# Last stage (embedding and its gate): fourth token block merged into the pass of the other three, with some weight columns streamed again unsplit

A Trainium2 kernel in Tile, reviewed for correctness before it was run.

## The reference

~~~python
import jax, jax.numpy as jnp
from jax import lax
import numpy as np
D_MODEL = 2048
BATCH = 1
SEQ = 512
DEPTH = 1
HEAD_DIM = 128
N_Q_HEADS = 8
N_KV_HEADS = 2
Q_GROUP = N_Q_HEADS // N_KV_HEADS
ATTN_W = N_Q_HEADS * HEAD_DIM
KV_W = N_KV_HEADS * HEAD_DIM
Q_BLOCK = 128
ROPE_AXIS_DIM = HEAD_DIM // 2
ROPE_THETA = 10000.0
GRID_W = 64
CONV_W = D_MODEL // 2
CONV_K = 3
OFF_Q = 0
OFF_K = OFF_Q + ATTN_W
OFF_V = OFF_K + KV_W
OFF_CH = OFF_V + KV_W
OFF_CB = OFF_CH + CONV_W
OFF_CC = OFF_CB + CONV_W
OFF_GA = OFF_CC + CONV_W
OFF_GC = OFF_GA + D_MODEL
W_IN = OFF_GC + D_MODEL
PEER_HEADS = 8
PEER_N_KEYS = 128
PEER_N_EXPERTS = PEER_N_KEYS * PEER_N_KEYS
PEER_DK = 256
PEER_HALF = PEER_DK // 2
PEER_TOPK = 16
PEER_CHUNK = 128
PLE_DIM = 256
EPS = 1e-6
kernel_name = 'hybrid_gqa_shortconv_peer_encoder_block'
def rms_norm(x, g):
    xf = x.astype(jnp.float32)
    y = xf * lax.rsqrt(jnp.mean(xf * xf, axis=-1, keepdims=True) + EPS)
    return (y * g.astype(jnp.float32)).astype(x.dtype)
def axial_rope_tables(S):
    rows = S // GRID_W
    row = jnp.repeat(jnp.arange(rows, dtype=jnp.int32), GRID_W, total_repeat_length=S)
    col = jnp.tile(jnp.arange(GRID_W, dtype=jnp.int32), rows)
    inv = ROPE_THETA ** (-jnp.arange(0, ROPE_AXIS_DIM, 2, dtype=jnp.float32) / ROPE_AXIS_DIM)
    ang_r = row.astype(jnp.float32)[:, None] * inv[None, :]
    ang_c = col.astype(jnp.float32)[:, None] * inv[None, :]
    ang = jnp.concatenate([ang_r, ang_r, ang_c, ang_c], axis=-1)
    return jnp.cos(ang), jnp.sin(ang)
def apply_rope(x, cos, sin):
    xf = x.astype(jnp.float32)
    xs = xf.reshape(*x.shape[:-1], 2, 2, ROPE_AXIS_DIM // 2)
    rot = jnp.stack([-xs[..., 1, :], xs[..., 0, :]], axis=-2).reshape(x.shape)
    return (xf * cos[None, :, None, :] + rot * sin[None, :, None, :]).astype(x.dtype)
def block_attention(q, k, v):
    B, S = q.shape[0], q.shape[1]
    nblk = S // Q_BLOCK
    qb = q.reshape(B, nblk, Q_BLOCK, N_KV_HEADS, Q_GROUP, HEAD_DIM).transpose(1, 0, 3, 4, 2, 5)
    kt = k.transpose(0, 2, 1, 3)
    vt = v.transpose(0, 2, 1, 3)
    scale = HEAD_DIM ** -0.5
    def one_block(qblk):
        s = jnp.einsum('bkgqd,bksd->bkgqs', qblk, kt).astype(jnp.float32) * scale
        pr = jax.nn.softmax(s, axis=-1).astype(vt.dtype)
        return jnp.einsum('bkgqs,bksd->bkgqd', pr, vt)
    o = lax.map(one_block, qb)
    return o.transpose(1, 0, 4, 2, 3, 5).reshape(B, S, ATTN_W)
def short_conv(u, w):
    return lax.conv_general_dilated(
        u, w[:, None, :].astype(u.dtype), window_strides=(1,), padding=((1, 1),),
        dimension_numbers=('NWC', 'WIO', 'NWC'), feature_group_count=u.shape[-1])
def peer(h, w_q, sub_keys, u, v):
    B, S, D = h.shape
    T = B * S
    hc = h.reshape(T // PEER_CHUNK, PEER_CHUNK, D)
    def one_chunk(xc):
        q = (xc @ w_q).reshape(PEER_CHUNK, PEER_HEADS, 2, PEER_HALF)
        s = jnp.einsum('thpc,hpnc->thpn', q, sub_keys).astype(jnp.float32)
        sv, si = lax.top_k(s, PEER_TOPK)
        cand = (sv[:, :, 0, :, None] + sv[:, :, 1, None, :]).reshape(PEER_CHUNK, PEER_HEADS, PEER_TOPK * PEER_TOPK)
        cidx = (si[:, :, 0, :, None] * PEER_N_KEYS + si[:, :, 1, None, :]).reshape(PEER_CHUNK, PEER_HEADS, PEER_TOPK * PEER_TOPK)
        tv, tpos = lax.top_k(cand, PEER_TOPK)
        eidx = jnp.take_along_axis(cidx, tpos, axis=-1)
        gate = jax.nn.softmax(tv, axis=-1).astype(xc.dtype)
        a = jnp.einsum('td,thkd->thk', xc, u[eidx])
        hid = jax.nn.gelu(a, approximate=False) * gate
        return jnp.einsum('thk,thkd->td', hid, v[eidx])
    return lax.map(one_chunk, hc).reshape(B, S, D)
def setup_inputs(seed: int = 0) -> dict:
    key = jax.random.key(seed)
    ks = jax.random.split(key, 20)
    f32 = jnp.float32
    nrm = lambda k, shape, s: jax.random.normal(k, shape, f32) * s
    gain = lambda k, shape: 1.0 + 0.05 * jax.random.normal(k, shape, f32)
    return {
        'x': nrm(ks[0], (BATCH, SEQ, D_MODEL), 1.0),
        'p': nrm(ks[1], (DEPTH, BATCH, SEQ, PLE_DIM), 1.0),
        'g_mix': gain(ks[2], (DEPTH, D_MODEL)),
        'w_in': nrm(ks[3], (DEPTH, D_MODEL, W_IN), D_MODEL ** -0.5),
        'g_q': gain(ks[4], (DEPTH, HEAD_DIM)),
        'g_k': gain(ks[5], (DEPTH, HEAD_DIM)),
        'conv_w': nrm(ks[6], (DEPTH, CONV_K, CONV_W), CONV_K ** -0.5),
        'w_attn_out': nrm(ks[7], (DEPTH, ATTN_W, D_MODEL), ATTN_W ** -0.5),
        'w_conv_out': nrm(ks[8], (DEPTH, CONV_W, D_MODEL), CONV_W ** -0.5),
        'w_out': nrm(ks[9], (DEPTH, D_MODEL, D_MODEL), D_MODEL ** -0.5),
        'g_ffn': gain(ks[10], (DEPTH, D_MODEL)),
        'w_peer_q': nrm(ks[11], (DEPTH, D_MODEL, PEER_HEADS * PEER_DK), D_MODEL ** -0.5),
        'peer_sub_keys': nrm(ks[12], (DEPTH, PEER_HEADS, 2, PEER_N_KEYS, PEER_HALF), PEER_HALF ** -0.5),
        'peer_u': nrm(ks[13], (DEPTH, PEER_N_EXPERTS, D_MODEL), D_MODEL ** -0.5),
        'peer_v': nrm(ks[14], (DEPTH, PEER_N_EXPERTS, D_MODEL), PEER_HEADS ** -0.5),
        'g_ple': gain(ks[15], (DEPTH, D_MODEL)),
        'w_ple': nrm(ks[16], (DEPTH, PLE_DIM, D_MODEL), PLE_DIM ** -0.5),
        'w_ple_gate': nrm(ks[17], (DEPTH, D_MODEL, D_MODEL), D_MODEL ** -0.5),
    }
def reference(x, p, g_mix, w_in, g_q, g_k, conv_w, w_attn_out, w_conv_out, w_out,
              g_ffn, w_peer_q, peer_sub_keys, peer_u, peer_v, g_ple, w_ple, w_ple_gate):
    B, S, _ = x.shape
    cos, sin = axial_rope_tables(S)
    for i in range(DEPTH):
        h = rms_norm(x, g_mix[i])
        z = h @ w_in[i]
        q = z[..., OFF_Q:OFF_K].reshape(B, S, N_Q_HEADS, HEAD_DIM)
        k = z[..., OFF_K:OFF_V].reshape(B, S, N_KV_HEADS, HEAD_DIM)
        v = z[..., OFF_V:OFF_CH].reshape(B, S, N_KV_HEADS, HEAD_DIM)
        c_h = z[..., OFF_CH:OFF_CB]
        c_b = z[..., OFF_CB:OFF_CC]
        c_c = z[..., OFF_CC:OFF_GA]
        gate_a = z[..., OFF_GA:OFF_GC]
        gate_c = z[..., OFF_GC:W_IN]
        q = apply_rope(rms_norm(q, g_q[i]), cos, sin)
        k = apply_rope(rms_norm(k, g_k[i]), cos, sin)
        y_attn = block_attention(q, k, v) @ w_attn_out[i]
        y_conv = (c_b * short_conv(c_c * c_h, conv_w[i])) @ w_conv_out[i]
        merged = jax.nn.sigmoid(gate_a) * y_attn + jax.nn.sigmoid(gate_c) * y_conv
        x = x + merged @ w_out[i]
        x = x + peer(rms_norm(x, g_ffn[i]), w_peer_q[i], peer_sub_keys[i], peer_u[i], peer_v[i])
        x = x + (p[i] @ w_ple[i]) * jax.nn.sigmoid(rms_norm(x, g_ple[i]) @ w_ple_gate[i])
    return x
_drawn_inputs = setup_inputs
def setup_inputs(seed=0):
    import zlib
    import numpy as np
    out = dict(_drawn_inputs(seed))
    spreads = {}
    factors = {'g_q': 8.0, 'g_k': 7.56, 'g_ple': 6.606}
    for name, (base, spread) in spreads.items():
        noise = np.random.default_rng([zlib.crc32(name.encode()), seed]).standard_normal(out[name].shape)
        drawn = base * np.exp(spread * noise) if base else spread * noise
        out[name] = __import__('jax').numpy.asarray(drawn.astype(out[name].dtype))
    for name, factor in factors.items():
        out[name] = (out[name] * factor).astype(out[name].dtype)
    return out
~~~

## The kernel before

This version passed the check below.

Parts that the change does not touch are left out, as marked.

~~~python
from contextlib import ExitStack
import numpy as np
import concourse.bass as bass
import concourse.tile as tile
from concourse import mybir
from concourse._compat import with_exitstack
F32 = mybir.dt.float32
F32R = mybir.dt.float32r
BF16 = mybir.dt.bfloat16
I32 = mybir.dt.int32
U32 = mybir.dt.uint32
AF = mybir.ActivationFunctionType
ALU = mybir.AluOpType
AX = mybir.AxisListType
P = 128
D = 2048
S = 512
NB = S // P
KC = D // P
HD = 128
NQ, NKV = 8, 2
ATTN_W = 1024
KV_W = 256
CONV_W = 1024
OFF_CH = ATTN_W + 2 * KV_W
OFF_CB = OFF_CH + CONV_W
OFF_CC = OFF_CB + CONV_W
OFF_GA = OFF_CC + CONV_W
OFF_GC = OFF_GA + D
W_IN = OFF_GC + D
PH = 8
TOPK = 16
PLE = 256
EPS = 1e-6
GRID_W = 64
NE = 16384
KKY = 2
WSG = 1
BGQ = 2.2
WSR = 8
BGA = 1.0
BGE = 0
LA = 24
BGV = 1.5
WSP = 8
WS0 = 4
BGF = 1.6
EV0 = 2
BG0 = 1.2
BGU = 1.33
BGP = 2.3
WSL = 0
BG1 = 2.2
BG2 = 1.5
BGD = 1.7
STEP = 2.45
VB = 7
WSH = 8
LAGC = 8
AHEAD = 3
NACT = 1
NROWS = 4
@with_exitstack
def block_kernel(ctx: ExitStack, tc: tile.TileContext, a, out):
    nc = tc.nc
    ctx.enter_context(tc.manual_schedule())
    def pool(name, bufs=1, **kw):
        return tc.tile_pool(name=name, bufs=bufs, **kw)
    cp = ctx.enter_context(pool("const"))
    wp = ctx.enter_context(pool("wts", side="right"))
    dp = ctx.enter_context(pool("dram", space=bass.MemoryType.DRAM))
    pp = ctx.enter_context(pool("psum", space=bass.MemoryType.PSUM))
    LOW, HIGH = ("b0", "b1", "b2", "b3"), ("b4", "b5", "b6", "b7")
    highs = ExitStack()
    high = [highs.enter_context(pool("psum_high", space=bass.MemoryType.PSUM))]
    every = [LOW + HIGH]
    banks_used = {}
    def bank(name, group=None):
        group = group or every[0]
        i = banks_used[group] = banks_used.get(group, -1) + 1
        tag = group[i % len(group)]
        return (pp if tag in LOW else high[0]).tile([P, 512], F32, name=name, tag=tag, bufs=1)
    class Stream:
        def __init__(self):
            self.items, self.loaded, self.parts, self.halves = [], 0, [], []
            self.used, self.share, self.turn = 0, 0, 0
        def restart(self, share):
            self.__init__()
            self.done, self.share = 0, share
        def add(self, w, k0, kn, n0, nn, raw=False, tile_of=None):
            self.items.append((w, k0, kn, n0, nn, raw, tile_of))
        def load(self, n=4):
            while self.loaded < len(self.items):
                w, k0, kn, n0, nn, raw, tile_of = self.items[self.loaded]
                if self.loaded >= self.used + getattr(tile_of, "depth", n):
                    break
                t = tile_of() if tile_of else wp.tile([P, kn * nn], F32, name="wraw", tag="wraw", bufs=4)
                src = w(k0, kn, n0, nn)
                if len(src.shape) == 4:
                    nc.sync.dma_start(t.rearrange("p (g k n) -> p g k n", g=src.shape[1], n=nn), src)
                else:
                    nc.sync.dma_start(t.rearrange("p (k n) -> p k n", k=kn), src)
                t = t.rearrange("p (k n) -> p k n", k=kn)
                kp = kn if raw else 512 // nn
                first = len(self.parts)
                for k in range(0, kn, kp):
                    self.parts.append((t[:, k:k + kp, :], raw))
                self.halves.append((first, kp, kn))
                self.loaded += 1
        def split(self, upto):
            for i in range(getattr(self, "done", 0), min(upto + 1, len(self.parts))):
                t, raw = self.parts[i]
                if not raw:
                    sh = [P, t.shape[1], t.shape[2]]
                    h = wp.tile(sh, F32R, name="wh", tag="wh", bufs=4)
                    l = wp.tile(sh, F32R, name="wl", tag="wl", bufs=4)
                    nc.scalar.activation(h, t, AF.Copy)
                    self.turn = self.turn % 8 + self.share
                    (nc.gpsimd if self.turn >= 8 else nc.vector).tensor_sub(l, t, h.bitcast(F32))
                    self.parts[i] = ((h, l), raw)
                self.done = i + 1
        def next(self):
            self.load()
            first, kp, kn = self.halves[self.used]
            self.used += 1
            self.load()
            stream = self
            class Piece:
                def __getitem__(self, j):
                    i = first + j // kp
                    stream.split(i + AHEAD)
                    t, raw = stream.parts[i]
# ... lines 133 to 136 left out
    class Ring:
        depth = 4 + 2 * NROWS - 1
        def __init__(self):
            self.i = 0
        def __call__(self):
            i = self.i % (4 + 2 * NROWS)
            self.i += 1
            if i < 4:
                return wp.tile([P, 1024], F32, name="wraw", tag="wraw", bufs=4)
# ... lines 146 to 148 left out
    def laid(name, kn0, nn0, off=0):
        w = a[name]
        def piece(k0, kn, n0, nn):
            j, n = k0 // kn0, kn // kn0
            assert nn == nn0 and (n0 - off) % nn == 0 and n * kn0 == kn and j * kn0 == k0
# ... lines 154 to 164 left out
    w_o, w_pq = laid("w_out", 2, 512), laid("w_peer_q", 4, 256)
    w_pg, w_pl = laid("w_ple_gate", 2, 512), laid("w_ple", 2, 512)
    def cols_f(w, kt, n0, raw=False, tile_of=None):
        for k0 in range(0, kt, 4):
            ws.add(w, k0, 4, n0, 256, raw, tile_of)
    def cols_t(w, kt, n0):
        for k0 in range(0, kt, 2):
            ws.add(w, k0, 2, n0, 512)
    for first in (True, False):
        for n in range(3 if first else 2):
            cols_t(wi, KC, n * 512)
        for c in range(8):
            for off in (OFF_CH, OFF_CC, OFF_CB):
                for k0 in (0, 8):
                    ws.add(wic, k0, 8, off + P * c, P, first, ring if first else None)
        for p_ in range(8):
            r = ring if first else None
            cols_f(wif, KC, OFF_GA + 256 * p_, False, r)
            cols_f(wif, KC, OFF_GC + 256 * p_, False, r)
            cols_f(w_ao, 8, 256 * p_, False, r)
            cols_f(w_co, 8, 256 * p_, False, r)
        for n in range(4):
            cols_t(w_o, KC, n * 512)
        for h in range(PH):
            cols_f(w_pq, KC, 256 * h, first)
    def mm3(ps, ah, al, bh, bl, first, last):
        nc.tensor.matmul(ps, ah, bh, start=first, stop=False)
        nc.tensor.matmul(ps, ah, bl, start=False, stop=False)
        nc.tensor.matmul(ps, al, bh, start=False, stop=last)
    ident = cp.tile([P, P], F32, name="ident")
    nc.gpsimd.memset(ident, 0.0)
    nc.gpsimd.affine_select(out=ident, in_=ident, compare_op=ALU.not_equal, fill=1.0, base=0,
                            pattern=[[-1, P]], channel_multiplier=1)
    def bcast(src, n):
        return bass.AP(tensor=src.tensor, offset=src.offset, ap=[[0, P], [1, n]])
    def rstd_of(ss, n, scale, dst, tmp_pool, nm):
        v = tmp_pool.tile([P, n], F32, name=nm + "v", tag="nt_v")
        r = tmp_pool.tile([P, n], F32, name=nm + "r", tag="nt_r")
        q = tmp_pool.tile([P, n], F32, name=nm + "q", tag="nt_q")
        nc.vector.tensor_scalar(v, ss, scale, EPS, op0=ALU.mult, op1=ALU.add)
        nc.scalar.activation(r, v, AF.Sqrt)
        nc.vector.reciprocal(r, r)
        nc.vector.tensor_mul(q, r, r)
        nc.vector.tensor_mul(q, q, v)
        nc.vector.tensor_scalar(q, q, -0.5, 1.5, op0=ALU.mult, op1=ALU.add)
        nc.vector.tensor_mul(dst, r, q)
    sm = ctx.enter_context(pool("small"))
    def transposed(src, hT, lT, b, nm):
        get = src if callable(src) else lambda q4: src[:, q4 * 512:(q4 + 1) * 512]
        ahead = [get(0), get(1)]
        late = []
        for q4 in range(4):
            s_ = ahead.pop(0)
            ps = bank(nm, LOW + HIGH[:2])
            for j in range(4):
                nc.tensor.transpose(ps[:, j * P:(j + 1) * P], s_[:, j * P:(j + 1) * P], ident)
            if q4 + 2 < 4:
                ahead.append(get(q4 + 2))
            pv = ps.rearrange("p (j t) -> p j t", t=P)
            hs = hT[:, q4 * 4:q4 * 4 + 4, b * P:(b + 1) * P]
            nc.scalar.activation(hs, pv, AF.Copy)
            late.append((lT[:, q4 * 4:q4 * 4 + 4, b * P:(b + 1) * P], pv, hs))
            if q4:
                l, p0_, h0_ = late.pop(0)
                nc.vector.tensor_sub(l, p0_, h0_.bitcast(F32))
        l, p0_, h0_ = late.pop(0)
        nc.vector.tensor_sub(l, p0_, h0_.bitcast(F32))
    def turner(srcs, gain, tile_of, group=None, keep=None):
        scaled = {}
        def scale(q4):
            if q4 < 4:
                cs_ = slice(q4 * 512, (q4 + 1) * 512)
                for i, (x, r, dst, b) in enumerate(srcs):
                    t = scaled[q4, i] = tile_of()
                    nc.vector.scalar_tensor_tensor(t, x[:, cs_], r, gain[:, cs_], op0=ALU.mult, op1=ALU.mult)
                    if keep is not None and i == 0:
                        nc.scalar.activation(keep[:, cs_], t, AF.Copy)
        def turn(q4):
            if q4 < 4:
                pss = []
                def evict():
                    (x, r, dst, b), ps = pss.pop(0)
                    pv = ps.rearrange("p (j t) -> p j t", t=P)
                    d = [y[:, q4 * 4:q4 * 4 + 4, b * P:(b + 1) * P] for y in dst]
                    nc.scalar.activation(d[0], pv, AF.Copy)
                    if len(d) > 1:
                        nc.vector.tensor_sub(d[1], pv, d[0].bitcast(F32))
                banks = group(q4) if callable(group) else group
                for i, src in enumerate(srcs):
                    if banks and len(pss) == len(banks):
                        evict()
                    t = scaled.pop((q4, i))
                    ps = bank("tq", banks)
                    for j in range(4):
                        nc.tensor.transpose(ps[:, j * P:(j + 1) * P], t[:, j * P:(j + 1) * P], ident)
                    pss.append((src, ps))
                scale(q4 + 2)
                while pss:
                    evict()
        scale(0)
        scale(1)
        turn(0)
        return turn
    xv = a["x"][0].rearrange("(b p) d -> b p d", p=P)
    TB = 2 * P
    TR = S - P
    u_t, v_t = a["peer_u"][0], a["peer_v"][0]
    gd = dp.tile([16, P, P, 16], F32, name="gd")
    gad = dp.tile([LA - LAGC, P, TB], F32, name="gad")
    x1d = dp.tile([2, P, D], F32, name="x1d")
    x2d = dp.tile([P, D], F32, name="x2d")
    idxA, gateA, dots, rsA, gp, x2A = {}, {}, {}, {}, [], {}
    def block_tiles(p_, b):
        idxA[b] = p_.tile([P, P], I32, name=f"idx{b}")
        gateA[b] = p_.tile([P, P], F32, name=f"gateA{b}")
        dots[b] = p_.tile([P, P], F32, name=f"dots{b}")
    def rows(nm="rows"):
        return rp.tile([P, D], F32, name=nm, tag="rows", bufs=NROWS)
    tbufs = [4]
    def tmp(shape, dt=F32, nm="t1"):
        return lt.tile([P] + shape, dt, name=nm, tag="t1", bufs=tbufs[0])
    def tA_pair():
        return [lta.tile([P, KC, P], F32R, name="tA" + s, tag="tA" + s) for s in "HL"]
    ssq = sm.tile([P, 4, 4], F32, name="ssq3")
    def square(x, acc):
        junk = sm.tile([P, 512], BF16, name="junk")
        nc.scalar.activation(junk, x, AF.Square, accum_out=acc)
    class Bg:
        def __init__(self):
            self.gens, self.ahead, self.out, self.credit = [], [], 0, 0.0
        def add(self, g):
            self.gens.append(g)
        def fill(self):
            while self.gens:
                s = getattr(self, "held", None) or next(self.gens[0], None)
                self.held = None
                if s is None:
                    self.gens.pop(0)
                elif self.out + s[0] > NROWS:
                    self.held = s
                    return
                else:
                    s[2]()
                    self.ahead.append(s)
                    self.out += s[0]
        def settle(self):
            while self.ahead:
                self.step(False)
        def step(self, fill=True):
            if fill:
                self.fill()
            if not self.ahead:
                return False
            s = self.ahead.pop(0)
            s[3]()
            self.out -= s[0]
            self.credit -= s[1]
            return True
        def __call__(self, us):
            self.credit = min(self.credit + us, 30.0)
            while self.credit > 0 and self.step():
                pass
        def drain(self):
            while self.step():
                pass
    bg = Bg()
    def gather(dst, src, ix):
        nc.gpsimd.indirect_dma_start(out=dst, out_offset=None, in_=src,
                                     in_offset=bass.IndirectOffsetOnAxis(ap=ix, axis=0))
    def u_steps(b, h):
        if b and h == 0:
            g = []
            def issue_h2():
                g.extend([rows("gffn1"), rows("x1")])
                nc.gpsimd.dma_start(g[0], bcast(a["g_ffn"], D))
                nc.gpsimd.dma_start(g[1], x1d[1])
# ... lines 341 to 386 left out
    def w_out(srcs, xts, us):
        nb = len(xts)
        ssn = sm.tile([P, nb, 4], F32, name="ssn", tag="ssn")
# ... lines 390 to 404 left out
        ssr = sm.tile([P, nb], F32, name="ssr", tag="ssr")
        rs1 = sm.tile([P, nb], F32, name="rs1", tag="rs1")
# ... lines 407 to 412 left out
    io16 = cp.tile([P, TOPK], BF16, name="io16")
    nc.gpsimd.iota(io16, pattern=[[1, TOPK]], base=0, channel_multiplier=0,
                   allow_small_or_imprecise_dtypes=True)
    io128 = cp.tile([P, P], F32, name="io128")
# ... lines 417 to 432 left out
    class Sel:
        def __init__(self, nb):
            self.nb = nb
            self.tv = lt.tile([P, nb, PH, TOPK], F32, name="tv", tag="tv")
            self.ij = [lt.tile([P, nb, P], F32, name=f"ij{s}", tag=f"ij{s}") for s in range(2)]
            self.gate = lt.tile([P, nb, P], F32, name="gate", tag="gate")
        def head(self, h, hp):
            nb, tv = self.nb, self.tv
            def t_(shape, dt, n, bufs=1):
                return lt.tile([P, nb] + shape, dt, name=n, tag=n, bufs=bufs)
# ... lines 443 to 452 left out
            z2 = lt.tile([P, nb, 100], F32, name="z2", tag="z")
# ... lines 454 to 485 left out
        def finish(self):
# ... lines 487 to 492 left out
            gs = lt.tile([P, nb * PH], F32, name="gs", tag="gs")
# ... lines 494 to 496 left out
    def scores(h, psA, psB, sel, blk):
        qA = tmp([256], nm="qa")
        nc.scalar.activation(qA, psA[:, :256], AF.Copy)
        hp = lt.tile([P, sel.nb, 2, P], F32, name="hp", tag="hp", bufs=2)
        if psB:
            qB = lt.tile([P, 2, TB], F32, name="qb", tag="h2B", bufs=6)
# ... lines 503 to 530 left out
        bg.add(u_steps(blk, h))
    def peer_q(tA, tB, sel, blk, us, before=None):
        run = []
        def advance():
# ... lines 535 to 573 left out
    hR = [actp.tile([P, KC, TR], F32R, name="hR" + s) for s in "HL"]
# ... lines 575 to 578 left out
    HW_ = P + 2
    x1_0 = fp.tile([P, D], F32, name="x1_0")
    h0 = [fp.tile([P, KC, P], F32R, name="h0" + s) for s in "HL"]
    conv0 = [fp.tile([P, 8, P], F32R, name="conv0" + s) for s in "HL"]
    attn0 = [fp.tile([P, 8, P], F32R, name="attn0" + s) for s in "HL"]
    kT = ap_.tile([P, NKV, S], F32, name="kT")
    vsb = ap_.tile([P, NB, KV_W], F32, name="vsb")
    cosT = ap_.tile([P, NB, HD], F32, name="cosT")
    sinT = ap_.tile([P, NB, HD], F32, name="sinT")
    gqk = ap_.tile([P, 2, HD], F32, name="gqk")
    cwT = ap_.tile([P, 24], F32, name="cwT")
    halo = ap_.tile([P, 8], F32, name="halo")
    def h_of(b):
        return (h0, 0) if b == 0 else (hR, (b - 1) * P)
    def tokens_by_512(blocks, us=0, also=None, group=None):
        pss = [bank("qkv", group) for _ in blocks]
        for kt in range(8):
# ... lines 596 to 605 left out
    with pool("p0", side="right") as p0:
        gmix = p0.tile([P, D], F32, name="gmix")
        xs = [x1_0] + [rows("x0") for _ in range(NB - 1)]
        for b in range(NB):
            if b:
                nc.sync.dma_start(xs[b], xv[b])
            else:
# ... lines 613 to 615 left out
                warm = sm.tile([P, 1], F32, name="warm", tag="rs0", bufs=4)
# ... lines 617 to 626 left out
        crow = p0.tile([24, P], F32, name="crow")
        nc.sync.dma_start(crow, a["conv_w"][0].rearrange("k (c p) -> (k c) p", p=P))
        def rms_x(b):
            sq = p0.tile([P, D], BF16, name="sq0")
            ss = sm.tile([P, 2], F32, name="ss0", bufs=2)
            rs = sm.tile([P, 1], F32, name="rs0", bufs=4)
# ... lines 633 to 639 left out
            return rs
        def scale_x(b, rs, eng):
            hb = rows("hb") if b == 0 else xs[b]
            if b == 0:
# ... lines 644 to 671 left out
    h0f = h0fs.enter_context(pool("h0f", side="right")).tile([P, KC, HW_], F32, name="h0f")
# ... lines 673 to 676 left out
    def norm_rope(qp, x, nb, nh, b0, gi):
        n = nb * nh
        ss = sm.tile([P, n], F32, name="ssq", tag="ssq")
        rs = sm.tile([P, n], F32, name="rsq", tag="rsq")
        xf = x.rearrange("p b h d -> p (b h d)")
        x3 = x.rearrange("p b h d -> p (b h) d")
        r = qp.tile([P, nb, nh, HD], F32, name="rot", tag="t1")
# ... lines 684 to 709 left out
    def att_steps(qT, nq):
        with pool("soft", side="right") as sp:
            PT, prev, avq = {}, [], []
            def finish(h, b, pr):
# ... lines 714 to 716 left out
                if b == 0:
                    PT[h] = sp.tile([P, 4, nq * P], F32, name="PT", bufs=2)
# ... lines 719 to 729 left out
            for h in range(NQ):
                for b in range(nq):
# ... lines 732 to 735 left out
                    mx = sm.tile([P, 1], F32, name="mx", bufs=2)
                    sum_ = sm.tile([P, 1], F32, name="sum", bufs=2)
                    pr = sp.tile([P, S], F32, name="pr", bufs=3)
# ... lines 739 to 751 left out
            yield
    def conv_bank(tiles, x, nt, nm, us):
        ps = bank(nm, conv_banks[0])[:, :nt]
        for k0 in (0, 8):
# ... lines 756 to 765 left out
    def conv_steps(x, nt, out_, us):
        no = out_[0].shape[2]
        with pool("cv") as cv:
            for c in range(8):
                got = []
                yield from conv_bank(got, x, nt, "ch", us)
                u = cv.tile([P, nt], F32, name="chs", bufs=2)
# ... lines 773 to 775 left out
                o = cv.tile([P, no], F32, name="cvo", bufs=2)
# ... lines 777 to 790 left out
                nc.vector.tensor_sub(out_[1][:, c, :], o, out_[0][:, c, :].bitcast(F32))
    def side_by_side(main, other, every, us):
        live = True
        for i, _ in enumerate(main):
# ... lines 795 to 799 left out
    def att0():
        with pool("qk0", side="right") as qp:
            qk = qp.tile([P, 1, NQ, HD], F32, name="qk")
            kk = qp.tile([P, NB, NKV, HD], F32, name="kk")
# ... lines 804 to 821 left out
    qT0 = fp.tile([P, NQ, P], F32, name="qT0")
# ... lines 823 to 873 left out
    gp.append(gps.enter_context(pool("psum_rows", space=bass.MemoryType.PSUM)).tile([P, D], F32, name="gp"))
    tA = [lt.tile([P, KC, P], F32, name="tA", tag="tAH")]
    turn = turner([(x1_0, rs[:, 0:1], tA, 0)], gffn, lambda: lt.tile([P, 512], F32, name="h2T", bufs=3),
# ... lines 877 to 891 left out
    convR = [mp.tile([P, 8, TR], F32R, name="convR" + s) for s in "HL"]
    qts = ExitStack()
    qT = qts.enter_context(pool("qT", side="right")).tile([P, NQ, TR], F32, name="qT")
    def att_rest():
        with pool("qk", side="right") as qp:
            qk = qp.tile([P, NB - 1, NQ, HD], F32, name="qk")
# ... lines 898 to 915 left out
    attnR = [mb.tile([P, NQ, TR], F32R, name="attnR" + s) for s in "HL"]
# ... lines 917 to 921 left out
    mrg = mrs.enter_context(pool("mrg", side="right")).tile([P, KC, TR], F32, name="mrg")
    with pool("mix2") as m2:
        for p_ in range(8):
            sg = {}
            for nm, xh, xl, kt in (("ga", hH, hL, KC), ("gc", hH, hL, KC), ("ya", attnH, attnL, 8),
# ... lines 927 to 937 left out
                for n in range(2):
# ... lines 939 to 942 left out
                    elif nm == "gc":
                        sg["gc", n] = m2.tile([P, TR], F32, name="sgc", bufs=2)
# ... lines 945 to 955 left out
    accB = [ac.tile([P, D], F32, name=f"accB{b}") for b in range(2)]
    block_tiles(ac, 1)
    ring = ac.tile([P, 9, TB], F32, name="ring")
    mns = ExitStack()
    mn = mns.enter_context(pool("main"))
    picks = mn.tile([P, 4, TB], F32, name="picks")
    pickT = [picks[:, i, :] for i in range(4)]
    def tB_pair():
        return [mn.tile([P, KC, TB], F32R, name="tB" + s, tag="tB" + s) for s in "HL"]
    lts = ExitStack()
    lta = lts.enter_context(pool("tA"))
    x1_1 = lta.tile([P, D], F32, name="x1_1")
# ... lines 968 to 981 left out
    keysT = load_keys(lt.tile([P, D], F32, name="keysT", tag="k8"))
# ... lines 983 to 986 left out
    turn = turner([(accB[0], rs[:, 1:2], tB, 0), (accB[1], rs[:, 2:3], tB, 1), (x1_1, rs[:, 0:1], tA, 0)], gffn,
                  lambda: lt.tile([P, 512], F32, name="h2B", tag="h2B", bufs=6))
# ... lines 989 to 994 left out
    def prepare():
# ... lines 996 to 1009 left out
        def one_hots(t0):
            oj = dn.tile([P, 4, P], F32, name="oj", tag="vraw", bufs=4)
            oi = dn.tile([P, 4, P], F32, name="oi", tag="vh" if t0 % 8 else "vl", bufs=VB)
# ... lines 1013 to 1025 left out
        for tg in range(16):
            st = dn.tile([P, P, 16], F32, name="Gst", tag="G", bufs=2)
# ... lines 1028 to 1040 left out
    NCH = NE // P
    LAG = LAGC
    uq, ga, hidp, gt = {}, {}, {}, {}
    uraw, vraw, vspl = {}, {}, {}
    def load_u(c):
        for s in range(2):
            t = wp.tile([P, D // 2], F32, name="uraw", tag="wraw", bufs=4)
            nc.sync.dma_start(t, a["peer_u_cols"][c, :, s * 1024:(s + 1) * 1024])
            uraw[c, s] = t.rearrange("p (k e) -> p k e", e=P)
    def load_v(p_, q):
        t = dn.tile([P, 2, 512], F32, name="vraw", tag="vraw", bufs=4)
        nc.sync.dma_start(t, a["peer_v_tiles"][p_, q].rearrange("p (c d) -> p c d", c=2))
        vraw[p_, q] = t
    def split_v(p_, q, parts):
        t = vraw[p_, q]
        for i in parts:
            h = dn.tile([P, 512], F32R, name="vh", tag="vh", bufs=VB)
            l = dn.tile([P, 512], F32R, name="vl", tag="vl", bufs=VB)
            nc.scalar.activation(h, t[:, i, :], AF.Copy)
            (nc.vector if only[0] and i else nc.gpsimd).tensor_sub(l, t[:, i, :], h.bitcast(F32))
            vspl[p_, q, i] = (h, l)
    def load_G(g8):
        t = dn.tile([P, 16, 8, 16], F32, name="G", tag="G", bufs=2)
        nc.sync.dma_start(t.rearrange("p g i t -> p g (i t)"),
                          gd[:, :, g8 * 8:(g8 + 1) * 8, :].rearrange("g j i t -> j g (i t)"))
        gt[g8] = t
    def split_u(c, q):
        t = uraw[c, q // 2][:, q % 2 * 4:q % 2 * 4 + 4, :]
        h = wp.tile([P, 4, P], F32R, name="uh", tag="wh", bufs=4)
        l = wp.tile([P, 4, P], F32R, name="ul", tag="wl", bufs=4)
        nc.scalar.activation(h, t, AF.Copy)
        (nc.gpsimd if q == 3 or (c < LA and q == 1) else nc.vector).tensor_sub(l, t, h.bitcast(F32))
        uq[c, q] = (h, l)
    def A(c, q, ps):
        h, l = uq.pop((c, q))
        for j in range(4):
            k = q * 4 + j
            mm3(ps, h[:, j, :], l[:, j, :], tB[0][:, k, :], tB[1][:, k, :], k == 0, k == KC - 1)
    def hid_of(c):
        i = c % 2
        if i == 0:
            hidp[c // 2] = [dn.tile([P, 2, TB], F32R, name="hid" + s, tag="hid" + s, bufs=4) for s in "HL"]
        h, l = hidp[c // 2]
        g = gt[c // 8][:, :, c % 8, :]
        if c < SP:
            t = picks[:, c % 4, :]
        else:
            t = ga.pop(c)
        nc.vector.tensor_mul(t.rearrange("p (g t) -> p g t", t=16), t.rearrange("p (g t) -> p g t", t=16), g)
        nc.scalar.activation(h[:, i, :], t, AF.Copy)
        nc.vector.tensor_sub(l[:, i, :], t, h[:, i, :].bitcast(F32))
        if 0 < c < SP - 3:
            load_ga(c + 3)
    def load_ga(c):
        nc.sync.dma_start(picks[:, c % 4, :], gad[c])
    def V(r, q, tb):
        ps = bank("o", ("b2", "b3"))
        ts_ = slice(tb * P, (tb + 1) * P)
        for c in range(4):
            h, l = hidp[2 * r + c // 2]
            i = c % 2
            vh, vl = vspl[2 * r + c // 2, q, i]
            mm3(ps, h[:, i, ts_], l[:, i, ts_], vh, vl, c == 0, c == 3)
        if tb:
            for c in range(4):
                del vspl[2 * r + c // 2, q, c % 2]
        add_up()
        full.append((q, tb, ps, r == NCH // 4 - 1))
    full = []
    sums = []
    def add_up():
        while sums:
            square(*sums.pop(0))
        while full:
            q, tb, v, last = full.pop()
            o = accB[tb][:, q * 512:(q + 1) * 512]
            nc.vector.tensor_add(o, v, o)
            if last:
                sums.append((o, ssq[:, tb, q:q + 1]))
    vq = [(2 * r + s, q) for r in range(NCH // 4) for q in range(4) for s in range(2)]
    vi = [0, 0]
    def v_load(n):
        for _ in range(n):
            if vi[0] < len(vq):
                load_v(*vq[vi[0]])
                vi[0] += 1
    def v_split(parts=(0, 1)):
        if vi[1] < len(vq):
            split_v(*vq[vi[1]], parts)
            if 1 in parts:
                del vraw[vq[vi[1]]]
                vi[1] += 1
    def last_tables():
        nonlocal gple, x2_0, praw, pT
        th = mn.tile([P, 2, D], F32, name="last", tag="tBH")
        tl = mn.tile([P, 2, 2, S], F32R, name="pT", tag="tBL")
        gple, x2_0 = th[:, 0], th[:, 1]
        pT = [tl[:, 0], tl[:, 1]]
        praw = picks.rearrange("p (j c) t -> p j (c t)", j=2)
        nc.sync.dma_start(praw, a["p_cols"].rearrange("p (j t) -> p j t", t=S))
        nc.sync.dma_start(gple, bcast(a["g_ple"], D))
        nc.sync.dma_start(x2_0, x2d)
        spare.extend(picks[:, 2 * i:2 * i + 2].rearrange("p c t -> p (c t)") for i in range(2))
        spare.extend(ring[:, 2 * i:2 * i + 2].rearrange("p c t -> p (c t)") for i in range(4))
        ws.restart(WSP)
        for first in (True, False):
            for n in range(4):
                cols_t(w_pl, 2, n * 512)
            for n in range(4):
                cols_t(w_pg, KC, n * 512)
    gple = x2_0 = praw = pT = None
    spare = []
    prep = prepare()
    only = [False]
    SP = LA - LAG
    def v_step(n):
        d = n // 2
        if n % 2 == 0:
            g = (d + 10) // 8
            if d % 8 == 6 and 1 < g < NCH // 8:
                load_G(g)
            for i in {0: (), 1: (d + 3,), 2: (d + 3,), 3: (d + 3, d + 4)}[d % 4]:
                if i < NCH:
                    hid_of(i)
# ... lines 1165 to 1170 left out
    for q in range(4):
        split_u(0, q)
        next(prep, None)
    pa, dve = None, 0.0
    for c in range(NCH + LAG):
        if c + 1 < NCH:
            load_u(c + 1)
        if c < NCH:
            pa = bank("a", ("b0", "b1"))[:, :TB]
        if c == LA - 5:
            for _ in prep:
# ... lines 1182 to 1190 left out
        if c == LA - 1:
            only[0] = True
            v_split()
            v_load(1)
            v_split()
        if c == LA:
            for i in range(4):
                hid_of(i)
            for n in range(2 * SP):
                v_step(n)
                bg(BGV)
        only[0] = c >= NCH or c == LA - 1
        if c == NCH:
            last_tables()
        if c == NCH + 2:
            ws.load()
            for j in range(2):
                nc.scalar.activation(pT[0][:, j], praw[:, j], AF.Copy)
                nc.gpsimd.tensor_sub(pT[1][:, j], praw[:, j], pT[0][:, j].bitcast(F32))
        if c == NCH + LAG - 1:
            ws.split(3)
        for q in range(4):
            if c < NCH:
                A(c, q, pa)
            if c + 1 < NCH:
                split_u(c + 1, q)
            if c < LA:
                dve += BGD
                while dve > 0:
                    dve -= next(prep, 100.0)
            if q % 2 == 1 and c >= LA:
                v_step(2 * (c - LAG) + q // 2)
            bg((BG0 if c < LA - 5 else BG0 / 3) if c < LA else BGU if c < NCH else BGV / 2)
        if c < NCH:
            t = ring[:, c % 9, :]
            nc.scalar.activation(t, pa, AF.Gelu)
            if c < SP:
                nc.scalar.dma_start(gad[c], t)
            else:
                ga[c] = t
    add_up()
    add_up()
    dns.close()
    ov = out[0].rearrange("(b p) d -> b p d", p=P)
    lps = ExitStack()
    lp = lps.enter_context(pool("ple"))
    x2 = [x2_0, None] + accB
    spare.extend(lp.tile([P, 512], F32, name="kept", bufs=6) for _ in range(6))
    def embed(blocks, ssq, us):
        nb = len(blocks)
        zH, zL = (lp.tile([P, KC, nb * P], F32R, name=nm, tag=nm) for nm in ("zH", "zL"))
        ss = sm.tile([P, nb], F32, name="ss3", tag="ss3")
        rs = sm.tile([P, nb], F32, name="rs3", tag="rs3")
        nc.vector.reduce_sum(ss, ssq, axis=AX.X)
        rstd_of(ss, nb, 1.0 / D, rs, sm, "n3")
        pws, turn = [], None
        for n in range(4):
            w = ws.next()
            ps = [bank("pw", LOW if nb > 1 else HIGH) for _ in blocks]
            for j in range(2):
                for i, b in enumerate(blocks):
                    bs = slice(b * P, (b + 1) * P)
                    mm3(ps[i], pT[0][:, j, bs], pT[1][:, j, bs], w[j][0], w[j][1], j == 0, j == 1)
            if nb > 1:
                pws.append([spare.pop() for _ in blocks])
                for i in range(nb):
                    nc.scalar.activation(pws[n][i], ps[i], AF.Copy)
            else:
                pws.append(ps)
            if n == 1:
                turn = turner([(x2[b], rs[:, i:i + 1], (zH, zL), i) for i, b in enumerate(blocks)], gple,
                              lambda: lp.tile([P, 512], F32, name="h3", tag="h3", bufs=6), LOW)
            if n > 1:
                turn(n - 1)
        turn(3)
        for n in range(4):
            ns = slice(n * 512, (n + 1) * 512)
            gts = [bank("gt", LOW) for _ in blocks]
            for k0 in range(0, KC, 2):
                w = ws.next()
                for j in range(2):
                    k = k0 + j
                    for i in range(nb):
                        bs = slice(i * P, (i + 1) * P)
                        mm3(gts[i], zH[:, k, bs], zL[:, k, bs], *w[j], k == 0, k == KC - 1)
                if n or k0 > 2:
                    bg(us)
            for i, b in enumerate(blocks):
                sg = lp.tile([P, 512], F32, name="sg3", bufs=2)
                nc.scalar.activation(sg, gts[i], AF.Sigmoid)
                nc.vector.tensor_mul(sg, pws[n][i], sg)
                nc.vector.tensor_add(x2[b][:, ns], x2[b][:, ns], sg)
                nc.sync.dma_start(ov[b][:, ns], x2[b][:, ns])
    embed([2, 3, 0], ssq[:, :3], BGP)
    bg.drain()
    gps.close()
    high[0] = ctx.enter_context(pool("psum_last", space=bass.MemoryType.PSUM))
    x2[1] = x2A[1]
    ws.share = WSL
    embed([1], ssq[:, 3:], 0)
    lps.close()
    mns.close()
_INS = ["x", "p", "g_mix", "w_in", "g_q", "g_k", "conv_w", "w_attn_out", "w_conv_out", "w_out",
        "g_ffn", "w_peer_q", "peer_sub_keys", "peer_u", "peer_v", "g_ple", "w_ple", "w_ple_gate"]
_FLAT = {"g_mix", "g_q", "g_k", "g_ffn", "g_ple"}
_PIECES = {"w_attn_out": (4, 256), "w_conv_out": (4, 256), "w_out": (2, 512), "w_peer_q": (4, 256),
           "w_ple": (2, 512), "w_ple_gate": (2, 512)}
def rope_tables():
    half = HD // 2
    pos = np.arange(S)
    inv = (np.float32(10000.0) ** (-np.arange(0, half, 2, dtype=np.float32) / np.float32(half))).astype(np.float32)
    row = (pos // GRID_W).astype(np.float32)[:, None] * inv[None, :]
# ... lines 1303 to 1306 left out
def columns_first(u):
    u = np.asarray(u).reshape(NE // P, P, KC, P)
    return np.ascontiguousarray(u.transpose(0, 3, 2, 1)).reshape(NE // P, P, D)
def pieces(w, kn, nn):
# ... lines 1311 to 1314 left out
def kernel(**inputs):
    import concourse.bacc as _bacc
    from concourse.bass_utils import run_bass_kernel_spmd as _run
    nc = _bacc.Bacc("TRN2", target_bir_lowering=False, num_devices=1)
    arrays, aps = {}, {}
    def give(name, v):
        v = np.ascontiguousarray(v)
        arrays[f"in_{name}_dram"] = v
        aps[name] = nc.dram_tensor(f"in_{name}_dram", v.shape, mybir.dt.from_np(v.dtype),
# ... lines 1324 to 1326 left out
    for name in _INS:
        if name in _PIECES:
            give(name, pieces(inputs[name][0], *_PIECES[name]))
        elif name == "w_in":
            give("w_in_qkv", pieces(inputs[name][0][:, :OFF_CH], 2, 512))
            give("w_in_conv", pieces(inputs[name][0][:, OFF_CH:OFF_GA], 8, P))
            give("w_in_gates", pieces(inputs[name][0][:, OFF_GA:], 4, 256))
        elif name == "p":
            give("p_cols", pieces(np.asarray(inputs[name])[0, 0].T, 2, S)[0, 0])
        elif name == "peer_sub_keys":
            keys = np.asarray(inputs[name])[0].reshape(2 * PH, P, P)
            give("peer_keys_cols", keys.transpose(2, 0, 1).reshape(P, 2 * PH * P))
# ... lines 1339 to 1345 left out
    out = nc.dram_tensor("out_dram", (1, S, D), F32, kind="ExternalOutput").ap()
# ... lines 1347 to 1351 left out
~~~

## The change

The last stage used to stream `w_ple` and `w_ple_gate` twice, once for blocks 2, 3 and 0 and once for block 1. The new version brings block 1 in from column group `JOIN` = 2 on, so that those gate weights are loaded and split once for all four blocks. Of the gate weights, only the first two column groups are streamed again for block 1. They, and block 1's `w_ple`, run as plain float32 matmuls on unsplit weights, with `p1` and `z1[2]` as float32 operands and a seven-slot weight buffer made of `wraw` and the freed `walone` tiles.

~~~diff
--- before.py
+++ after.py
@@ -47,10 +47,10 @@
 BGF = 1.6
 EV0 = 2
 BG0 = 1.2
 BGU = 1.33
-BGP = 2.3
-WSL = 0
+BGP = 2.7
+JOIN = 2
 BG1 = 2.2
 BG2 = 1.5
 BGD = 1.7
 STEP = 2.45
@@ -248,8 +248,10 @@
                     d = [y[:, q4 * 4:q4 * 4 + 4, b * P:(b + 1) * P] for y in dst]
                     nc.scalar.activation(d[0], pv, AF.Copy)
                     if len(d) > 1:
                         nc.vector.tensor_sub(d[1], pv, d[0].bitcast(F32))
+                    if len(d) > 2:
+                        nc.scalar.activation(d[2], pv, AF.Copy)
                 banks = group(q4) if callable(group) else group
                 for i, src in enumerate(srcs):
                     if banks and len(pss) == len(banks):
                         evict()
@@ -1129,8 +1131,20 @@
             split_v(*vq[vi[1]], parts)
             if 1 in parts:
                 del vraw[vq[vi[1]]]
                 vi[1] += 1
+    class Alone:
+        depth = 6
+        def __init__(self):
+            self.i = 0
+        def in_slot(self):
+            return self.i % 7 > 2
+        def __call__(self):
+            i = self.i % 7
+            self.i += 1
+            if i > 2:
+                return wp.tile([P, 1024], F32, name="wraw", tag="wraw", bufs=4)
+            return lp.tile([P, 1024], F32, name="walone", bufs=3)
     def last_tables():
         nonlocal gple, x2_0, praw, pT
         th = mn.tile([P, 2, D], F32, name="last", tag="tBH")
         tl = mn.tile([P, 2, 2, S], F32R, name="pT", tag="tBL")
@@ -1142,14 +1156,21 @@
         nc.sync.dma_start(x2_0, x2d)
         spare.extend(picks[:, 2 * i:2 * i + 2].rearrange("p c t -> p (c t)") for i in range(2))
         spare.extend(ring[:, 2 * i:2 * i + 2].rearrange("p c t -> p (c t)") for i in range(4))
         ws.restart(WSP)
-        for first in (True, False):
-            for n in range(4):
-                cols_t(w_pl, 2, n * 512)
-            for n in range(4):
-                cols_t(w_pg, KC, n * 512)
+        for n in range(4):
+            cols_t(w_pl, 2, n * 512)
+        for n in range(4):
+            if n == JOIN:
+                for m in range(4):
+                    ws.add(w_pl, 0, 2, m * 512, 512, True)
+            cols_t(w_pg, KC, n * 512)
+        alone = Alone()
+        for n in range(JOIN):
+            for k0 in range(0, KC, 2):
+                ws.add(w_pg, k0, 2, n * 512, 512, True, alone)
     gple = x2_0 = praw = pT = None
+    p1 = ring[:, 8].rearrange("p (j t) -> p j t", j=2)
     spare = []
     prep = prepare()
     only = [False]
     SP = LA - LAG
@@ -1205,8 +1226,9 @@
         if c == NCH + 2:
             ws.load()
             for j in range(2):
                 nc.scalar.activation(pT[0][:, j], praw[:, j], AF.Copy)
+                nc.scalar.activation(p1[:, j], praw[:, j, P:2 * P], AF.Copy)
                 nc.gpsimd.tensor_sub(pT[1][:, j], praw[:, j], pT[0][:, j].bitcast(F32))
         if c == NCH + LAG - 1:
             ws.split(3)
         for q in range(4):
@@ -1234,61 +1256,90 @@
     ov = out[0].rearrange("(b p) d -> b p d", p=P)
     lps = ExitStack()
     lp = lps.enter_context(pool("ple"))
     x2 = [x2_0, None] + accB
-    spare.extend(lp.tile([P, 512], F32, name="kept", bufs=6) for _ in range(6))
-    def embed(blocks, ssq, us):
-        nb = len(blocks)
-        zH, zL = (lp.tile([P, KC, nb * P], F32R, name=nm, tag=nm) for nm in ("zH", "zL"))
+    early = [lp.tile([P, 1024], F32, name="walone", bufs=3) for _ in range(3)]
+    order = [2, 3, 0, 1]
+    pw1 = []
+    zH, zL = (lp.tile([P, KC, 3 * P], F32R, name=nm) for nm in ("zH", "zL"))
+    z1 = []
+    def rms(ssq, nb):
         ss = sm.tile([P, nb], F32, name="ss3", tag="ss3")
         rs = sm.tile([P, nb], F32, name="rs3", tag="rs3")
         nc.vector.reduce_sum(ss, ssq, axis=AX.X)
         rstd_of(ss, nb, 1.0 / D, rs, sm, "n3")
-        pws, turn = [], None
-        for n in range(4):
+        return rs
+    def h3():
+        return lp.tile([P, 512], F32, name="h3", tag="h3", bufs=6)
+    def block_1():
+        bg.drain()
+        gps.close()
+        high[0] = ctx.enter_context(pool("psum_last", space=bass.MemoryType.PSUM))
+        x2[1] = x2A[1]
+        z1.extend(rp.tile([P, KC, P], dt, name="z1", tag="rows", bufs=NROWS) for dt in (F32R, F32R, F32))
+        rs = rms(ssq[:, 3:], 1)
+        return turner([(x2[1], rs, z1, 0)], gple, h3, HIGH)
+    rs = rms(ssq[:, :3], 3)
+    pws = []
+    for n in range(4):
+        w = ws.next()
+        ps = [bank("pw", LOW) for _ in range(3)]
+        pws.append([early[i][:, n * 512:(n + 1) * 512] if n < 2 else spare.pop() for i in range(3)])
+        for i, b in enumerate(order[:3]):
+            bs = slice(b * P, (b + 1) * P)
+            for j in range(2):
+                mm3(ps[i], pT[0][:, j, bs], pT[1][:, j, bs], w[j][0], w[j][1], j == 0, j == 1)
+        for i in range(3):
+            nc.scalar.activation(pws[n][i], ps[i], AF.Copy)
+        if n == 1:
+            turn = turner([(x2[b], rs[:, i:i + 1], (zH, zL), i) for i, b in enumerate(order[:3])], gple, h3, LOW)
+        if n > 1:
+            turn(n - 1)
+    turn(3)
+    def finish_columns(n, i, ps):
+        ns, b = slice(n * 512, (n + 1) * 512), order[i]
+        sg = lp.tile([P, 512], F32, name="sg3", bufs=2)
+        nc.scalar.activation(sg, ps, AF.Sigmoid)
+        nc.vector.tensor_mul(sg, pws[n][i] if i < 3 else pw1[n], sg)
+        nc.vector.tensor_add(x2[b][:, ns], x2[b][:, ns], sg)
+        nc.sync.dma_start(ov[b][:, ns], x2[b][:, ns])
+    turn = None
+    for n in range(4):
+        nb = 3 if n < JOIN else 4
+        if n == JOIN:
+            for m in range(4):
+                w = ws.next()
+                pw1.append(bank("pw", HIGH))
+                for j in range(2):
+                    nc.tensor.matmul(pw1[m], p1[:, j], w[j], start=j == 0, stop=j == 1)
+        gts = [bank("gt", LOW) for _ in range(nb)]
+        for k0 in range(0, KC, 2):
             w = ws.next()
-            ps = [bank("pw", LOW if nb > 1 else HIGH) for _ in blocks]
-            for j in range(2):
-                for i, b in enumerate(blocks):
-                    bs = slice(b * P, (b + 1) * P)
-                    mm3(ps[i], pT[0][:, j, bs], pT[1][:, j, bs], w[j][0], w[j][1], j == 0, j == 1)
-            if nb > 1:
-                pws.append([spare.pop() for _ in blocks])
-                for i in range(nb):
-                    nc.scalar.activation(pws[n][i], ps[i], AF.Copy)
-            else:
-                pws.append(ps)
-            if n == 1:
-                turn = turner([(x2[b], rs[:, i:i + 1], (zH, zL), i) for i, b in enumerate(blocks)], gple,
-                              lambda: lp.tile([P, 512], F32, name="h3", tag="h3", bufs=6), LOW)
-            if n > 1:
-                turn(n - 1)
-        turn(3)
-        for n in range(4):
-            ns = slice(n * 512, (n + 1) * 512)
-            gts = [bank("gt", LOW) for _ in blocks]
-            for k0 in range(0, KC, 2):
-                w = ws.next()
+            for i in range(nb):
                 for j in range(2):
                     k = k0 + j
-                    for i in range(nb):
-                        bs = slice(i * P, (i + 1) * P)
-                        mm3(gts[i], zH[:, k, bs], zL[:, k, bs], *w[j], k == 0, k == KC - 1)
-                if n or k0 > 2:
-                    bg(us)
-            for i, b in enumerate(blocks):
-                sg = lp.tile([P, 512], F32, name="sg3", bufs=2)
-                nc.scalar.activation(sg, gts[i], AF.Sigmoid)
-                nc.vector.tensor_mul(sg, pws[n][i], sg)
-                nc.vector.tensor_add(x2[b][:, ns], x2[b][:, ns], sg)
-                nc.sync.dma_start(ov[b][:, ns], x2[b][:, ns])
-    embed([2, 3, 0], ssq[:, :3], BGP)
-    bg.drain()
-    gps.close()
-    high[0] = ctx.enter_context(pool("psum_last", space=bass.MemoryType.PSUM))
-    x2[1] = x2A[1]
-    ws.share = WSL
-    embed([1], ssq[:, 3:], 0)
+                    zh, zl = (zH[:, k, i * P:(i + 1) * P], zL[:, k, i * P:(i + 1) * P]) if i < 3 else (
+                        z1[0][:, k, :], z1[1][:, k, :])
+                    mm3(gts[i], zh, zl, *w[j], k == 0, k == KC - 1)
+            if n < JOIN - 1 and (n or k0 > 2):
+                bg(BGP)
+            if n == JOIN - 1:
+                if k0 < 8:
+                    bg(BGP)
+                elif k0 == 8:
+                    turn = block_1()
+                else:
+                    turn(k0 // 2 - 4)
+        for i in range(nb):
+            finish_columns(n, i, gts[i])
+    for n in range(JOIN):
+        ps = bank("gt", LOW)
+        for k0 in range(0, KC, 2):
+            w = ws.next()
+            for j in range(2):
+                k = k0 + j
+                nc.tensor.matmul(ps, z1[2][:, k, :], w[j], start=k == 0, stop=k == KC - 1)
+        finish_columns(n, 3, ps)
     lps.close()
     mns.close()
 _INS = ["x", "p", "g_mix", "w_in", "g_q", "g_k", "conv_w", "w_attn_out", "w_conv_out", "w_out",
         "g_ffn", "w_peer_q", "peer_sub_keys", "peer_u", "peer_v", "g_ple", "w_ple", "w_ple_gate"]
~~~

## The check

The check is the build for the chip, then a run in the instruction-level simulator with its race detector on. The run must end, and the outputs must be finite and agree with the reference within bounds. The ways it can end:

A. it passes
B. a data race: two accesses to the same memory (SBUF, PSUM or DRAM) that nothing orders, a PSUM bank conflict among them
C. a semaphore race: a wait that different increments can meet, or an increment or clear that is not ordered with a wait and can change what the wait sees
D. deadlock or hang: instructions wait on each other for ever, whether the build finds the cycle, the simulator stops, or the run times out
E. NaN or inf turns up in an output or on the way
F. wrong values: finite, but they differ from the reference by more than the check allows
G. a read of memory that was never written or still holds another tile's data, or an access out of bounds
H. the build refuses the kernel: no space, an operand or instruction that the hardware rules do not allow, or a check of the builder such as low-precision accumulation
I. the chip stops the program with an error

## The review, before the run

**Ring slot 8, the new home of `p1`.** This place deserves the least trust.

- `p1 = ring[:, 8]...` borrows a slot of the gelu ring. The old code used slots 0 to 7 as `spare`, and only after the chunk loop. `p1` is written inside the loop, at the top of trip `c == NCH + 2` = 130, by `nc.scalar.activation(p1[:, j], praw[:, j, P:2 * P], AF.Copy)`.
- Gelu outputs go to `t = ring[:, c % 9, :]`, and `ga[c] = t` keeps the view. The last writer of slot 8 is c = 125, since 125 = 13·9 + 8.
- Its consumer is `hid_of(125)`, called from `v_step`. With n = 2(c − 8) at q = 1, d = c − 8. The table gives `2: (d + 3,)`, so chunk 125 needs d = 122, and 122 % 4 = 2 fits. That is c = 130, q = 1.
- `hid_of(125)` is therefore issued in the same trip as the `p1` copy, but after it, because the copy stands before the `for q` loop.
- All accesses are to one tile, so Tile orders them as written: gelu, `p1` copy, then the in-place `nc.vector.tensor_mul(t..., t..., g)`. There is no race. The order itself is wrong.

There are two consequences, both finite:

- The hidden values of chunk 125 become p·G instead of gelu(a)·G, which corrupts blocks 2 and 3 through `accB`.
- The multiplication also destroys `p1`. G holds 128 picks per token over 16384 experts, about 0.8 % nonzero, so `p1` is almost all zeros when the `pw1` matmuls read it. Block 1 loses nearly its whole `p @ w_ple` term, whose elements are of order one. That far exceeds rounding.

**Weight stream counts.**
- There are 4 + 16 + 4 + 16 = 40 default items, then 16 `Alone` items. The consumer makes 4 + 16 + 4 + 16 + 16 `next()` calls, which matches.
- `Alone` has 4 `wraw` and 3 `walone` slots and depth 6, so seven items are live including the one in use.
- Item 40 is first loaded when used = 36, during n = 3. The `early` tiles were last read by `finish_columns` at n = 1, so the slots free without a cycle.
- Item 43 takes the `wraw` slot of item 36, which is already consumed.
- Raw items have one part with kp = 2. `split` skips them.

**Space.** The `ple` pool has 12 KiB `walone`, 48 KiB `zH`/`zL`, 12 KiB `h3` and 4 KiB `sg3`. That equals the old total, where `kept` took the 12 KiB.

**Spare buffers.** Six pops for n = 2 and 3 meet six entries (two from `picks`, four from `ring`). `praw` has been read by then.

**Rows.** `z1` takes three of four `rows` slots after `bg.drain()`. One remains for `x2A[1]` if it lives there, though its allocation is not shown.

**PSUM.** The HIGH banks are reopened after `gps.close()`. Block 1's transposes rotate through them before the four `pw1` tiles keep them. Each `gts` group needs at most four LOW banks. Every accumulation has a whole bank to itself, and 512 float32 outputs fit one bank, which the Trainium skill ("PSUM — Partial Sum Buffer") gives as the limit.

**Turner.** `turn(0)` runs inside `turner`, and k0 = 10, 12, 14 give 1, 2, 3. All of `z1` is written before n = 2 reads it. The new `d[2]` copy is written from the same PSUM view as the others.

**Numerics.** Plain float32 operands on both sides are consistent with the unsplit path already used for `w_pq`. `in_slot` has no use in the lines shown and is harmless.

Chances: A 6 %, B 2 %, C 1 %, D 3 %, E 1 %, F 83 %, G 2 %, H 2 %, I 0 %.

Forecast: F

## The result

The version gave wrong values.

~~~text
output 0 (1, 512, 2048): relative error 2.322e-01 (under 2e-2 is asked for); farthest at (0, 148, 244): -0.521910548210144 for 4.3977885246276855
~~~

## The repair

A later version passed the same check. Against the failing version:

~~~diff
--- before.py
+++ after.py
@@ -1221,22 +1221,23 @@
                 v_step(n)
                 bg(BGV)
         only[0] = c >= NCH or c == LA - 1
         if c == NCH:
             last_tables()
         if c == NCH + 2:
             ws.load()
             for j in range(2):
                 nc.scalar.activation(pT[0][:, j], praw[:, j], AF.Copy)
-                nc.scalar.activation(p1[:, j], praw[:, j, P:2 * P], AF.Copy)
                 nc.gpsimd.tensor_sub(pT[1][:, j], praw[:, j], pT[0][:, j].bitcast(F32))
         if c == NCH + LAG - 1:
             ws.split(3)
+            for j in range(2):
+                nc.scalar.activation(p1[:, j], praw[:, j, P:2 * P], AF.Copy)
         for q in range(4):
             if c < NCH:
                 A(c, q, pa)
             if c + 1 < NCH:
                 split_u(c + 1, q)
             if c < LA:
                 dve += BGD
                 while dve > 0:
                     dve -= next(prep, 100.0)
~~~

## Which parts matter

Each of these was run through the same check:

- only the part of the repair at lines 1230 to 1230 (from `nc.scalar.activation(p1[:, j], praw[:, j, P:2 * P], AF.Copy)`) of the failing version: gave wrong values, as before
- only the part of the repair at lines 1234 to 1234 (from `for q in range(4):`) of the failing version: passed the check

## Why

**Fault.** `p1` borrows slot 8 of the gelu ring while that slot still holds a chunk waiting to be used. These are the lines that cause it:

- `p1 = ring[:, 8].rearrange("p (j t) -> p j t", j=2)`
- `nc.scalar.activation(p1[:, j], praw[:, j, P:2 * P], AF.Copy)`, placed under `if c == NCH + 2:`

**Order of events.** Gelu results go to `t = ring[:, c % 9, :]`. The last trip to write slot 8 is c = 125, because 125 = 13·9 + 8. The view waits in `ga[125]` until `hid_of(125)`.

`v_step` takes n = 2(c − 8) + q // 2 and works on d = n // 2. Chunk 125 is d + 3 for d = 122, which is c = 130 at q = 1. The trip c = 130 is also `NCH + 2`, and the copy into `p1` stands above the `for q` loop. So in that trip the code does the following:

1. Block 1's columns of `praw` overwrite the gelu results of chunk 125.
2. `hid_of(125)` pops the same bytes and multiplies them in place by `g`.

After this, chunk 125's hidden values are p·G instead of gelu·G, and `p1` holds p·G instead of p. A token has 8 · 16 = 128 picks among 16384 experts, so on average about 0.8 % of G is nonzero and `p1` is nearly empty. The `pw1` matmuls then give block 1 almost no `p @ w_ple` term.

The farthest element fits this. Token 148 lies in 128 to 255, which is block 1, and it reads -0.52 where 4.40 is wanted. A term of order one, lost on a quarter of the tokens, is also in keeping with an overall error of 2.322e-01.

**The repair.** It moves the copy to `if c == NCH + LAG - 1:`, which is c = 135. By then slot 8 has no user left. Chunks 126 and 127 are the last to be consumed, at c = 131, from slots 0 and 1, and no gelu is written once c reaches `NCH`. `praw` is still whole, because `spare` is popped only after the loop.

- **Late copy alone: passed.** It refills `p1` after the multiplication, and that is what removes the reported error.
- **Removal of the early copy alone: wrong values.** `p1` then keeps the gelu·G product of chunk 125, so block 1 still lacks its term.

By the code, the late copy alone leaves chunk 125 wrong for blocks 2 and 3, because the early copy still runs ahead of `hid_of(125)`. That chunk is one of 128, and its error stayed under 2e-2. For this second harm the single part satisfies the check without curing the fault. Removing the early copy is the line that cures it, so the full repair needs both.

**Not settled.** No run measures the size of the chunk 125 error. The error value of the failing partial run is not given. Lines 1165 to 1170, which hold the rest of `v_step`, are left out, although the printed part already fixes the order of the `hid_of` calls.

## On a chip

The same wrong values would be expected on a chip, with no error raised, because the overwrite and the in-place multiply are in the program's own order and do not depend on timing. This rests on the code; nothing was run on a chip.

## The review in hindsight

The review was right. The deciding step was counting both sides of slot 8: 125 = 13·9 + 8 for the last writer, and d = 122, c = 130, q = 1 for the consumer. It then noticed that "the copy stands before the `for q` loop". It also saw that Tile would order these accesses, so the outcome would be wrong values and not a race.

It named two consequences and put the weight on block 1's lost `p @ w_ple` term. The failing token 148 and the partial runs bear this out.

It measured the harm against rounding ("far exceeds rounding"); the check's bound of 2e-2 is printed only with the result, so it could not be used beforehand. One weakness is that it gave no size at all for the chunk 125 corruption, which it listed first. The run with only the late copy shows that, taken alone, this corruption stays below 2e-2. An estimate of one chunk in 128, on two of four blocks, would have suggested that it is by far the smaller of the two.

## What to carry to other kernels

When a change lends a slot of a rotating buffer to a new value, find that slot's last writer and last reader in trip numbers, with the consumer's lag included, and place the new write after both. Look for in-place operations on the old view as well, since here the old consumer also destroyed the new value. Dependency tracking orders accesses as they are written and does not object to an overwrite that comes too early in the code. A pass after part of a fix does not prove that all the data is right: here, by the code, one wrong chunk of 128 stayed under the tolerance.
